# A change to a kernel

A Trainium2 kernel in Tile. Each change is traced through the code before it is run; then its result is given, and at the end why.

## The inputs

From the reference program:

~~~python
D_MODEL = 1024
BATCH = 1
SEQ = 1024
DEPTH = 2
A_GROUPS = 8
A_GROUP_DIM = 64
A_CHUNK = 128
B_HEADS = 8
B_HEAD_DIM = 64
B_KV_GROUPS = 2
B_HPG = B_HEADS // B_KV_GROUPS
CMP_BLOCK = 32
CMP_STRIDE = 16
CMP_HIDDEN = 128
SLC_BLOCK = 64
SLC_TOP_N = 16
WINDOW = 512
Q_BLOCK = 128
FORCED_SCORE = 1e4
REL_BUCKETS = 32
REL_MAX_DIST = 2048
CONV_WIDTH = 31
FFN_DIM = 2816
FFN_CONV_WIDTH = 3
LN_EPS = 1e-5
ALPHA = (2 * DEPTH) ** 0.25
BETA = (8 * DEPTH) ** -0.25
N_AB = (DEPTH + 1) // 2
N_C = DEPTH // 2
A_WIDTH = A_GROUPS * A_GROUP_DIM
B_WIDTH = B_HEADS * B_HEAD_DIM
KV_WIDTH = B_KV_GROUPS * B_HEAD_DIM
AB_IN_WIDTH = 2 * A_WIDTH + B_WIDTH + 6 * KV_WIDTH + 3 * B_HEADS
MIX_WIDTH = A_WIDTH + B_WIDTH
kernel_name = 'hybrid_gmlp_nsa_conformer_convffn_deepnorm'
_first_inputs = setup_inputs
_narrow_inputs = setup_inputs
~~~

The reference program's inputs, by name, type and shape:

~~~text
x: float32 [1, 1024, 1024]
rel_table: float32 [32, 8]
ab_w_in: float32 [1, 1024, 2328]
ab_sgu_ln_g: float32 [1, 512]
ab_sgu_ln_b: float32 [1, 512]
ab_sgu_w: float32 [1, 8, 128, 128]
ab_sgu_b: float32 [1, 8, 128]
ab_cmp_pe_k: float32 [1, 32, 64]
ab_cmp_w1_k: float32 [1, 2048, 128]
ab_cmp_w2_k: float32 [1, 128, 64]
ab_cmp_pe_v: float32 [1, 32, 64]
ab_cmp_w1_v: float32 [1, 2048, 128]
ab_cmp_w2_v: float32 [1, 128, 64]
ab_w_out: float32 [1, 1024, 1024]
c_w_in: float32 [1, 1024, 2048]
c_b_in: float32 [1, 2048]
c_dw_w: float32 [1, 31, 1024]
c_dw_b: float32 [1, 1024]
c_norm_g: float32 [1, 1024]
c_norm_b: float32 [1, 1024]
c_w_out: float32 [1, 1024, 1024]
ffn_w_up: float32 [2, 1024, 5632]
ffn_conv_w: float32 [2, 3, 5632]
ffn_conv_b: float32 [2, 5632]
ffn_w_down: float32 [2, 2816, 1024]
ln_mix_g: float32 [2, 1024]
ln_mix_b: float32 [2, 1024]
ln_ffn_g: float32 [2, 1024]
ln_ffn_b: float32 [2, 1024]
~~~

## The kernel

This version passes the check below.

~~~python
import math
from contextlib import ExitStack
import numpy as np
import concourse.bass as bass
import concourse.tile as tile
from concourse import mybir
from concourse._compat import with_exitstack
F32 = mybir.dt.float32
F32R = mybir.dt.float32r
I32 = mybir.dt.int32
AF = mybir.ActivationFunctionType
OP = mybir.AluOpType
PSUM = bass.MemoryType.PSUM
D = 1024
T = 1024
H = 512
ALPHA = (2 * 2) ** 0.25
EPS = 1e-5
NPAIR = 22
KG = [(0, 8), (8, 16), (16, 22)]
FW = 1152
F2W = 256
VEC = {}
_n = 0
for _name, _w in (("cbin", 16), ("dww", 248), ("dwb", 8), ("cng", 8), ("cnb", 8),
                  ("fw0", 132), ("fb0", 44), ("fw1", 132), ("fb1", 44)):
    VEC[_name] = (_n, _w)
    _n += _w
NVEC = _n
@with_exitstack
def trunk_kernel(ctx, tc, xt, wab, wv, w280, wst, sgub, sgulg, sgulb, pe_k, pe_v, w1k, w1v, w2k, w2v,
                 relt, oneh, ident_in, wout, cwin, cwout, wup, wdn, wlast, vecs, flag, lns, xn, out):
    nc = tc.nc
    pool = lambda name, **k: tc.tile_pool(name=name, bufs=1, reuse_waits="tile", **k)
    const = ctx.enter_context(tc.tile_pool(name="const", bufs=1))
    wp = ctx.enter_context(tc.tile_pool(name="wp", bufs=1))
    ap = ctx.enter_context(tc.tile_pool(name="ap", bufs=1))
    es = ExitStack()
    pe_ = ExitStack()
    ps = pe_.enter_context(pool("ps", space=PSUM))
    def A(tag, dtype=F32, shape=(128, 8, 512), name="A"):
        return ap.tile(list(shape), dtype, name=name, tag=tag, bufs=2)
    def W4(dtype, shape=(128, 1024), name="w", tag="wr"):
        return wp.tile(list(shape), dtype, name=name, tag=tag, bufs={"wr": 3, "wh": 3, "wl": 3}[tag])
    def pss(name="s", shape=(128, 512)):
        return ps.tile(list(shape), F32, name=name, tag="s", bufs=4)
    def psb(name="b", shape=(128, 1024)):
        return ps.tile(list(shape), F32, name=name, tag="b", bufs=2)
    def split(hi, lo, src, leng=None):
        nc.scalar.activation(hi, src, AF.Copy)
        (leng or nc.vector).tensor_tensor(lo, src, hi.bitcast(F32), op=OP.subtract)
    def wload(src, n=1024, leng=None):
        raw = W4(F32, name="wraw")
        wh = W4(F32R, name="wh", tag="wh")
        wl = W4(F32R, name="wl", tag="wl")
        nc.sync.dma_start(raw[:, :n], src)
        nc.scalar.activation(wh[:, :n], raw[:, :n], AF.Copy)
        for c0 in range(0, n, 512):
            c = slice(c0, min(n, c0 + 512))
            (leng or nc.gpsimd).tensor_tensor(wl[:, c], raw[:, c], wh[:, c].bitcast(F32), op=OP.subtract)
        return wh, wl
    def mm3(out_, ah, al, bh, bl, first, last):
        nc.tensor.matmul(out_, ah, bl, start=first, stop=False)
        nc.tensor.matmul(out_, al, bh, start=False, stop=False)
        nc.tensor.matmul(out_, ah, bh, start=False, stop=last)
    def mtile(out_, w, xh, xl, kn=8):
        wh, wl = w
        for k in range(kn):
            s = slice(k * 128, (k + 1) * 128)
            mm3(out_, wh[:, s], wl[:, s], xh[:, k, :], xl[:, k, :], k == 0, k == kn - 1)
    XT = {}
    def load_x(h):
        xh, xl = XT[h] = A("xh", F32R, name="XTh"), A("xl", F32R, name="XTl")
        raw = xp.tile([128, 8, 512], F32, name="xraw", bufs=2)
        cuts = (0, 2, 4, 6, 8) if h else (0, 1, 2, 3, 4, 6, 8)
        for k0, k1 in zip(cuts, cuts[1:]):
            k = slice(k0, k1)
            nc.sync.dma_start(raw[:, k, :], xt[h, :, k, :])
            split(xh[:, k, :], xl[:, k, :], raw[:, k, :])
            yield
    def rev(t_, a, n):
        return t_[:, a + n - 1:(a - 1 if a else None):-1]
    def rstd_of(mv, tmp):
        nc.vector.tensor_scalar(tmp[:, 0:1], mv[:, 1:2], EPS, None, op0=OP.add)
        nc.gpsimd.tensor_tensor(tmp[:, 1:2], tmp[:, 0:1], half, op=OP.pow)
        return tmp[:, 1:2]
    half4 = const.tile([128, 4], F32, name="half4")
    nc.gpsimd.memset(half4, -0.5)
    half = half4[:, 0:1]
    uT = A("z", F32, (128, 4, 1024), name="uT")
    def u_tile(m, w, h):
        p = pss("pu")
        mtile(p, w, *XT[h])
        nc.scalar.activation(uT[:, m, h * H:(h + 1) * H], p, AF.Gelu_apprx_tanh)
    xs = ExitStack()
    xp = xs.enter_context(pool("xraw"))
    x0 = load_x(0)
    wu = [(W4(F32, name="wraw"), W4(F32R, name="wh", tag="wh"), W4(F32R, name="wl", tag="wl")) for _ in range(2)]
    for c0 in (0, 512):
        for m in range(2):
            raw, wh, wl = (t_[:, c0:c0 + 512] for t_ in wu[m])
            nc.sync.dma_start(raw, wab[m][:, c0:c0 + 512])
            split(wh, wl, raw, nc.gpsimd if m else None)
            next(x0)
    for h in range(2):
        for _ in x0 if h == 0 else load_x(1):
            pass
        p = [pss("pu") for _ in range(2)]
        for k in range(8):
            s = slice(k * 128, (k + 1) * 128)
            for m in range(2):
                wh, wl = wu[m][1:]
                xh, xl = (t_[:, k, :] for t_ in XT[h])
                nc.tensor.matmul(p[m], wh[:, s], xh, start=k == 0, stop=False)
                nc.tensor.matmul(p[m], wl[:, s], xh, start=False, stop=False)
                nc.tensor.matmul(p[m], wh[:, s], xl, start=False, stop=k == 7)
        for m in range(2):
            nc.scalar.activation(uT[:, m, h * H:(h + 1) * H], p[m], AF.Gelu_apprx_tanh)
    xs.close()
    ident = const.tile([128, 128], F32, name="ident")
    vec = const.tile([128, NVEC], F32, name="vec")
    V = {n: vec[:, o:o + w] for n, (o, w) in VEC.items()}
    flg = const.tile([128, 1], F32, name="flg")
    def col(n, i):
        return V[n][:, i:i + 1]
    fd = tc.dram_tile([8, FW + F2W], F32, name="fd")
    mixd = tc.dram_tile([8, 128, 1024], F32, name="mixd")
    def tables():
        nc.sync.dma_start(ident, ident_in)
        nc.sync.dma_start(vec, vecs)
        nc.sync.dma_start(flg, flag)
        with pool("tab") as tp:
            rt = tp.tile([33, 8], F32, name="rt")
            nc.sync.dma_start(rt, relt)
            oh = tp.tile([33, FW + F2W], F32, name="oh")
            nc.sync.dma_start(oh, oneh)
            for c0 in range(0, FW + F2W, 512):
                c1 = min(c0 + 512, FW + F2W)
                p = pss("ptab")
                nc.tensor.matmul(p[:8, :c1 - c0], rt, oh[:, c0:c1], start=True, stop=True)
                fs = tp.tile([8, 512], F32, name="fs", bufs=2)
                nc.vector.tensor_scalar(fs[:, :c1 - c0], p[:8, :c1 - c0], -1.0, None, op0=OP.mult)
                nc.sync.dma_start(fd[:, c0:c1], fs[:, :c1 - c0])
    with pool("gm") as gp:
        for m in range(2, 4):
            w = wload(wab[m])
            for h in range(2):
                u_tile(m, w, h)
        wvh = gp.tile([128, 8, 512], F32R, name="wvh")
        wvl = gp.tile([128, 8, 512], F32R, name="wvl")
        for c in range(4):
            raw = W4(F32, (128, 2, 512), name="wvraw")
            nc.sync.dma_start(raw, wv[c])
            split(wvh[:, 2 * c:2 * c + 2, :], wvl[:, 2 * c:2 * c + 2, :], raw, nc.gpsimd)
        wsr = W4(F32, (128, 8, 128), name="wsr")
        nc.sync.dma_start(wsr, wst)
        nc.gpsimd.affine_select(wsr, wsr, pattern=[[0, 8], [1, 128]], compare_op=OP.is_ge, fill=0.0, base=0,
                                channel_multiplier=-1)
        wsh = gp.tile([128, 8, 128], F32R, name="wsh")
        wsl = gp.tile([128, 8, 128], F32R, name="wsl")
        split(wsh, wsl, wsr)
        bT_s = gp.tile([128, 4, 128], F32, name="bTs")
        nc.sync.dma_start(bT_s, sgub)
        lg = gp.tile([128, 512], F32, name="lg")
        lb = gp.tile([128, 512], F32, name="lb")
        for t_, s_ in ((lg, sgulg), (lb, sgulb)):
            nc.sync.dma_start(t_, bass.AP(tensor=s_.tensor, offset=s_.offset, ap=[[0, 128], [1, 512]]))
        tables()
        for c in range(8):
            h, tt = divmod(c, 4)
            xh, xl = XT[h]
            ts = slice(tt * 128, (tt + 1) * 128)
            p = pss("pv")
            for k in range(8):
                mm3(p, xh[:, k, ts], xl[:, k, ts], wvh[:, k, :], wvl[:, k, :], k == 0, k == 7)
            vg = gp.tile([128, 512], F32, name="vg", bufs=2)
            nc.scalar.activation(vg, p, AF.Gelu_apprx_tanh)
            st = gp.tile([128, 6], F32, name="vst", bufs=2)
            mv = gp.tile([128, 2], F32, name="vmv", bufs=2)
            tm = gp.tile([128, 2], F32, name="vtm", bufs=2)
            nc.vector.bn_stats(st, vg)
            nc.vector.bn_aggr(mv, st)
            r = rstd_of(mv, tm)
            nc.vector.tensor_scalar(vg, vg, mv[:, 0:1], r, op0=OP.subtract, op1=OP.mult)
            nc.gpsimd.tensor_tensor(vg, vg, lg, op=OP.mult)
            nc.gpsimd.tensor_tensor(vg, vg, lb, op=OP.add)
            vh = gp.tile([128, 512], F32R, name="vh", bufs=2)
            vl = gp.tile([128, 512], F32R, name="vl", bufs=2)
            split(vh, vl, vg)
            pg = psb("pg", (128, 4, 256))
            for pr in range(4):
                s = slice(pr * 128, (pr + 1) * 128)
                mm3(pg[:, pr, :], vh[:, s], vl[:, s], wsh[:, 2 * pr:2 * pr + 2, :], wsl[:, 2 * pr:2 * pr + 2, :],
                    True, True)
            cs = slice(c * 128, (c + 1) * 128)
            at = gp.tile([128, 4, 128], F32, name="at", bufs=1)
            for hf in range(2):
                r_ = slice(hf * 64, hf * 64 + 64)
                nc.vector.tensor_tensor(at[r_], pg[r_, :, hf * 128:(hf + 1) * 128], bT_s[r_], op=OP.add)
            nc.vector.tensor_tensor(at, at, uT[:, :, cs], op=OP.mult)
            nc.sync.dma_start(mixd[:4, :, cs].rearrange("m p t -> p m t"), at)
    kp = es.enter_context(pool("kv"))
    vcc = kp.tile([128, 2, 128], F32R, name="vcc")
    nc.gpsimd.memset(vcc.bitcast(F32)[64:], 0.0)
    gates = kp.tile([128, 8, 24], F32, name="gates")
    KS = {}
    for n in "sw":
        KS[n] = kp.tile([128, 2, 2, 1088 if n == "s" else 1024], F32R, name="K" + n)
    KX = KS["s"]
    KC, KS["s"] = KX[:, :, :, :64], KX[:, :, :, 64:]
    with pool("cmp") as cp:
        K2 = {}
        for m, pe in ((4, pe_k), (5, pe_v)):
            k2 = K2[m] = cp.tile([128, 2, 2, 1074], F32R, name=f"k2{m}")
            nc.gpsimd.memset(k2[:, :, :, 1057:].bitcast(F32), 0.0)
            w = wload(wab[m])
            per = cp.tile([128, 32], F32, name="per")
            nc.sync.dma_start(per, pe)
            for g in range(2):
                split(k2[:, 0, g, 1025:1057], k2[:, 1, g, 1025:1057], per)
            for h in range(2):
                p = pss("pk")
                mtile(p, w, *XT[h])
                c0 = h * H
                a, b = slice(0, 64), slice(64, 128)
                split(k2[a, 0, 0, c0 + 1:c0 + 513], k2[a, 1, 0, c0 + 1:c0 + 513], p[a])
                split(k2[b, 0, 1, c0:c0 + 512], k2[b, 1, 1, c0:c0 + 512], p[b])
                kf = k2.bitcast(F32)
                lo = max(c0, 1)
                nc.sync.dma_start(kf[b, :, 0, lo:c0 + 512], kf[a, :, 0, lo + 1:c0 + 513])
                if h == 1:
                    nc.sync.dma_start(kf[b, :, 0, H:H + 1], kf[a, :, 0, H + 1:H + 2])
                nc.sync.dma_start(kf[a, :, 1, c0 + 1:c0 + 513], kf[b, :, 1, c0:c0 + 512])
        def keys(i, n):
            w = wload(wab[6 + i])
            K = KS[n]
            for h in range(2):
                p = pss("pk")
                mtile(p, w, *XT[h])
                cs = slice(h * H, (h + 1) * H)
                for g in range(2):
                    a = slice(g * 64, g * 64 + 64)
                    b = slice(64 - g * 64, 128 - g * 64)
                    split(K[a, g, 0, cs], K[a, g, 1, cs], p[a])
                    nc.sync.dma_start(K.bitcast(F32)[b, g, :, cs], K.bitcast(F32)[a, g, :, cs])
        w2t = A("z", F32R, (128, 2, 2, 128), name="w2")
        W2 = {}
        for m, w2 in ((4, w2k), (5, w2v)):
            W2[m] = w2h, w2l = w2t[:, m - 4, 0], w2t[:, m - 4, 1]
            raw = W4(F32, (128, 128), name="w2r")
            nc.sync.dma_start(raw, w2)
            split(w2h, w2l, raw)
        keys(0, "s")
        HID = {}
        for m, w1 in ((4, w1k), (5, w1v)):
            k2 = K2[m]
            p = pss("ph")
            for half_ in range(2):
                wh, wl = wload(w1[half_])
                for i in range(8):
                    rp = half_ * 8 + i
                    s = slice(i * 128, (i + 1) * 128)
                    e = 1 + 2 * rp
                    rh = k2[:, 0, :, e:e + 1041:16]
                    rl = k2[:, 1, :, e:e + 1041:16]
                    mm3(p[:, :132], wh[:, s], wl[:, s], rh, rl, rp == 0, rp == 15)
            bias = cp.tile([128, 1], F32, name="cb", bufs=2)
            nc.vector.tensor_copy(bias, p[:, 64:65])
            hid = cp.tile([128, 2, 64], F32, name="hid")
            nc.scalar.activation(hid, p[:, :132].rearrange("p (g c) -> p g c", c=66)[:, :, :64], AF.Gelu_apprx_tanh,
                                 bias=bias)
            hh = cp.tile([128, 2, 64], F32R, name=f"hh{m}")
            hl = cp.tile([128, 2, 64], F32R, name=f"hl{m}")
            split(hh, hl, hid)
            HID[m] = hh, hl
        keys(1, "w")
        for m, w2 in ((4, w2k), (5, w2v)):
            hh, hl = HID[m]
            w2h, w2l = W2[m]
            p = pss("pc")
            if m == 4:
                mm3(p[:, :128], w2h, w2l, hh, hl, True, True)
                pv_ = p[:, :128].rearrange("p (g c) -> p g c", c=64)
                split(KC[:, :, 0, :], KC[:, :, 1, :], pv_)
            else:
                for g in range(2):
                    mm3(p[:64, g * 64:(g + 1) * 64], hh[:, g, :], hl[:, g, :], w2h[:, :64], w2l[:, :64], True, True)
                    split(vcc[:64, g, :64], vcc[:64, g, 64:], p[:64, g * 64:(g + 1) * 64])
    kp = es.enter_context(pool("kv2"))
    VT = kp.tile([128, 8, 2, 2, 128], F32R, name="VT")
    with pool("qk") as qp:
        wsth = qp.tile([128, 8, 280], F32R, name="w280h")
        wstl = qp.tile([128, 8, 280], F32R, name="w280l")
        QS = {}
        for h in range(2):
            QS[h] = A("xh" if h else "z", F32R, name="QS")
            for m in range(4):
                w = wload(wab[8 + m])
                p = pss("pq")
                mtile(p, w, *XT[h])
                ql = qp.tile([128, 512], F32R, name="ql")
                for e in range(2):
                    a = slice(e * 64, e * 64 + 64)
                    q_ = QS[h][a, 2 * m + e, :]
                    nc.scalar.activation(q_, p[a], AF.Copy, scale=-0.125)
                    nc.vector.scalar_tensor_tensor(ql[a], p[a], -0.125, q_.bitcast(F32), op0=OP.mult, op1=OP.subtract)
                for e in range(2):
                    a = slice(e * 64, e * 64 + 64)
                    b = slice(64 - e * 64, 128 - e * 64)
                    nc.sync.dma_start(QS[h].bitcast(F32)[b, 2 * m + e, :], ql.bitcast(F32)[a])
                if h == 0:
                    c = slice(2 * m, 2 * m + 2)
                    raw = W4(F32, (128, 2, 280), name="wraw")
                    nc.sync.dma_start(raw, w280[m])
                    split(wsth[:, c, :], wstl[:, c, :], raw, nc.gpsimd)
            xh, xl = XT[h]
            for tt in range(4):
                c = 4 * h + tt
                ts = slice(tt * 128, (tt + 1) * 128)
                p = pss("pv")
                for k in range(8):
                    mm3(p[:, :280], xh[:, k, ts], xl[:, k, ts], wsth[:, k, :], wstl[:, k, :], k == 0, k == 7)
                pv_ = p[:, :256].rearrange("p (s g d) -> p s g d", s=2, g=2)
                split(VT[:, c, :, :, :64], VT[:, c, :, :, 64:], pv_)
                nc.scalar.activation(gates[:, c, :], p[:, 256:280], AF.Tanh, scale=0.5)
                nc.vector.tensor_scalar(gates[:, c, :], gates[:, c, :], 1.0, 0.5, op0=OP.add, op1=OP.mult)
    Z = {}
    ST = {}
    def product(lhs, src, kn, done, banks=None):
        for dh in range(2):
            p = banks() if banks and dh == 0 else [psn("d", "pd") for _ in range(4)]
            for b in range((kn + 1) // 2):
                nb = min(2, kn - 2 * b)
                wh, wl = wload(src(dh, b)[:, :nb * 512], nb * 512)
                for tt in range(4):
                    ts = slice(tt * 128, (tt + 1) * 128)
                    for i in range(nb):
                        k = 2 * b + i
                        h_, l_ = lhs(k)
                        s = slice(i * 512, (i + 1) * 512)
                        mm3(p[tt], h_[:, ts], l_[:, ts], wh[:, s], wl[:, s], k == 0, k == kn - 1)
                    if 2 * b + 2 >= kn:
                        done(tt, dh, p[tt])
                yield
    def into(h, first, last):
        z = Z[h]
        if last:
            st = ST[h] = (fp if h else const).tile([128, 4, 2, 6], F32, name="st")
        def f(tt, dh, p):
            zs = z[:, tt, dh * 512:(dh + 1) * 512]
            if first:
                nc.vector.scalar_tensor_tensor(zs, zs, ALPHA, p, op0=OP.mult, op1=OP.add)
            else:
                nc.vector.tensor_tensor(zs, zs, p, op=OP.add)
            if last:
                nc.vector.bn_stats(st[:, tt, dh, :], zs)
        return f
    def mixed(h, m_):
        for k in range(8):
            if h:
                raw = tmp("mraw")
                nc.sync.dma_start(raw, mixd[k, :, H:])
            elif k % 2 == 0:
                raws = W4(F32, (128, 2, 512), name="mraw")
                nc.sync.dma_start(raws, mixd[k:k + 2, :, :H].rearrange("m p t -> p m t"))
            split(*m_[k], raw if h else raws[:, k % 2], None if h else nc.gpsimd)
            if k % 2:
                yield
    def out_proj(h, m_, banks=None):
        Z[h] = A("z", F32, (128, 4, 1024), name="Z")
        for tt in range(4):
            nc.sync.dma_start(Z[h][:, tt, :], xn[h, :, tt, :])
        return product(lambda k: m_[k], lambda dh, b: wout[dh * 4 + b], 8, into(h, True, True), banks)
    def go_banks():
        b = [psb("pd", (128, 2, 512)) for _ in range(2)]
        return [b[i // 2][:, i % 2] for i in range(4)]
    def late(qi):
        if qi == 0:
            mh, ml = A("xh", F32R, name="MTh"), A("xl", F32R, name="MTl")
            m0.extend((mh[:, k, :], ml[:, k, :]) for k in range(8))
            LATE.append(mixed(0, m0))
            next(LATE[0])
            next(LATE[0])
        elif qi == 1:
            for _ in LATE[0]:
                pass
        else:
            if len(LATE) == 1:
                LATE.append(out_proj(0, m0, go_banks))
            next(LATE[1])
    m0 = []
    LATE = []
    pe_.close()
    ps = es.enter_context(pool("ps1", space=PSUM))
    with pool("att") as tp:
        units = [(h, m, qi) for h in range(2) for m in range(4) for qi in range(4)]
        TB = {}
        PT = {}
        def tables_of(h, m):
            nb = 512 * (h + 1)
            B = []
            bcm = tp.tile([128, 2, 120], F32, name="bcm", bufs=2)
            nc.gpsimd.memset(bcm[:, :, :57], 1e30)
            for e in range(2):
                hd = 2 * m + e
                b_ = W4(F32, (128, 1152), name="B")
                nc.sync.dma_start(b_[:, 128:128 + nb], bass.AP(tensor=fd.tensor, offset=fd.offset + hd * (FW + F2W),
                                                               ap=[[1, 128], [1, nb]]))
                B.append(b_)
                nc.gpsimd.tensor_copy(bcm[:, e, 57:88], b_[:, 128:609:16])
                if h == 1:
                    nc.gpsimd.tensor_copy(bcm[:, e, 88:120], b_[:, 624:1121:16])
                    nc.sync.dma_start(b_[:, :128], bass.AP(tensor=fd.tensor, offset=fd.offset + hd * (FW + F2W) + FW,
                                                           ap=[[1, 128], [1, 128]]))
            return B, bcm
        def front(u):
            h, m, qi = units[u]
            g = m // 2
            if qi == 0:
                TB[h, m] = tables_of(h, m)
            B, bcm = TB[h, m]
            qb = 4 * h + qi
            n = 128 * (qb + 1)
            nn = min(n, 512)
            k0 = n - nn
            far = qb >= 4
            nw = 640 if far else nn
            slot = (("xh", "xl", "", "z", "xl"), ("xh", "xl", "", "z", "xl", "z"))[h]
            slot = slot[u % len(slot)] if u < 30 else ("", "z")[u - 30]
            if slot:
                P = A(slot, F32, (128, 2, 1792), name="P")
            else:
                P = tp.tile([128, 2, 1792], F32, name="P")
            nc.gpsimd.memset(P[:, :, 1728:], 0.0)
            mx = tp.tile([128, 2, 3], F32, name="mx", bufs=4)
            sm = tp.tile([128, 2, 3], F32, name="sm", bufs=4)
            for e in range(2):
                hd = 2 * m + e
                q_ = QS[h][:, hd, qi * 128:(qi + 1) * 128]
                def ttr(dst, src, tab, mi, init=1e30):
                    nc.vector.tensor_tensor_reduce(dst, src, tab, 1.0, init, op0=OP.add, op1=OP.min,
                                                   accum_out=mx[:, e, mi:mi + 1])
                def logits(o, K, a, b):
                    nc.tensor.matmul(o, q_, K[:, 0, a:b], start=True, stop=False)
                    nc.tensor.matmul(o, q_, K[:, 1, a:b], start=False, stop=True)
                def ex(i, o, ln_, mi):
                    nc.scalar.activation(P[:, e, o:o + ln_], P[:, e, o:o + ln_], AF.Exp, bias=mx[:, e, mi:mi + 1],
                                         scale=-1.0, accum_out=sm[:, e, i:i + 1])
                Ls = psb("Ls")
                s0, n1 = (0, 512) if qb == 7 else (64, n) if qb < 3 else (544 - n // 2, n // 2 - 32)
                if qb == 7:
                    logits(Ls[:, :512], KS["s"][:, g], 0, 512)
                else:
                    logits(Ls[:, s0 - 64:s0 + n1], KX[:, g], 0, 64 + n1)
                if n > n1:
                    logits(Ls[:, s0 + n1:s0 + n], KS["s"][:, g], n1, n)
                ttr(P[:, e, :n], Ls[:, s0:s0 + n], rev(B[e], 128, n), 1)
                ex(1, 0, n, 1)
                Lw = psb("Lw")
                logits(Lw[:, :nn], KS["w"][:, g], k0, k0 + nn)
                if far:
                    logits(Lw[:, 512:640], KS["w"][:, g], k0 - 128, k0)
                Lc = Ls[:, s0 - 64:s0]
                if qb == 7:
                    Lc = Lw[:, 640:704]
                    logits(Lc, KC[:, g], 0, 64)
                ttr(P[:, e, 1024:1024 + nw], Lw[:, :nw], rev(B[e], 128 + nn - nw, nw), 2)
                ttr(P[:, e, 1664:1728], Lc, rev(bcm[:, e, :], 8 * qb, 64), 0)
                ex(2, 1024, nw, 2)
                ex(0, 1664, 64, 0)
            nc.vector.tensor_scalar(sm, sm, 1e-30, None, op0=OP.max)
            nc.vector.reciprocal(sm, sm)
            nc.vector.tensor_tensor(sm, sm, gates[:, qb, 6 * m:6 * m + 6].rearrange("p (e b) -> p e b", e=2),
                                    op=OP.mult)
            if qb == 0:
                nc.vector.tensor_scalar(sm[:, :, 0:1], sm[:, :, 0:1], flg, None, op0=OP.mult)
            for i, o, ln_ in ((1, 0, n), (2, 1024, nw), (0, 1664, 64)):
                for e in range(2):
                    nc.gpsimd.tensor_scalar(P[:, e, o:o + ln_], P[:, e, o:o + ln_], sm[:, e, i:i + 1], 0.0,
                                            op0=OP.mult, op1=OP.add)
            PT[u] = P
        def back(u):
            h, m, qi = units[u]
            g = m // 2
            qb = 4 * h + qi
            k0 = max(0, 128 * (qb + 1) - 512)
            nn = 128 * (qb + 1) - k0
            P = PT.pop(u)
            tiles = [(kt * 128, 128, VT[:, kt, 0, g, :]) for kt in range(qb + 1)]
            tiles += [(1024 + i * 128, 128, VT[:, k0 // 128 + i, 1, g, :]) for i in range(nn // 128)]
            if qb >= 4:
                tiles.append((1536, 128, VT[:, k0 // 128 - 1, 1, g, :]))
            tiles.append((1664, 128, vcc[:, g, :]))
            O = ps.tile([128, 256], F32, name="O", bufs=1)
            for i0 in range(0, len(tiles), 2):
                grp = tiles[i0:i0 + 2]
                pt = ps.tile([128, 2, 256], F32, name="pt", bufs=3)
                for j, (o, kn, _) in enumerate(grp):
                    for e in range(2):
                        nc.tensor.transpose(pt[:, j, e * 128:(e + 1) * 128], P[:, e, o:o + kn], ident)
                pth = W4(F32R, (128, 2, 256), name="pth", tag="wh")
                ptl = W4(F32R, (128, 2, 256), name="ptl", tag="wl")
                ng = len(grp)
                split(pth[:, :ng], ptl[:, :ng], pt[:, :ng])
                for j, (o, kn, v_) in enumerate(grp):
                    f, l = i0 + j == 0, i0 + j == len(tiles) - 1
                    nc.tensor.matmul(O, v_, pth[:, j], start=f, stop=False)
                    nc.tensor.matmul(O, v_, ptl[:, j], start=False, stop=l)
                if u >= 30 and i0 == 6:
                    late(2)
            osb = tp.tile([128, 256], F32, name="osb", bufs=2)
            nc.scalar.activation(osb, O, AF.Copy)
            osw = tp.tile([128, 128], F32, name="osw", bufs=2)
            nc.sync.dma_start(osw[0:64], osb[64:128, 0:128])
            nc.sync.dma_start(osw[64:128], osb[0:64, 128:256])
            qs_ = slice(qb * 128, (qb + 1) * 128)
            nc.gpsimd.tensor_tensor(osw[0:64], osb[0:64, 0:128], osw[0:64], op=OP.add)
            nc.gpsimd.tensor_tensor(osw[64:128], osb[64:128, 128:256], osw[64:128], op=OP.add)
            nc.sync.dma_start(mixd[4 + m, :, qs_], osw)
        ahead = 0
        for u in range(32):
            front(u)
            if u >= 30:
                continue
            if u >= ahead:
                back(u - ahead)
            if u == 28:
                late(0)
        for u in range(30 - ahead, 30):
            back(u)
        late(1)
        for u in range(30, 32):
            back(u)
    es.close()
    fp = ctx.enter_context(pool("ffn"))
    ps = ctx.enter_context(pool("ps2", space=PSUM))
    def tmp(name, w=512, bufs=4):
        return fp.tile([128, w], F32, name=name, tag="t", bufs=bufs)
    def psn(tag, name, shape=(128, 512)):
        return ps.tile(list(shape), F32, name=name, tag=tag, bufs={"u": 2, "d": 4, "c": 2}[tag])
    def rstd4(mv):
        t_ = fp.tile([128, 2, 4], F32, name="r4")
        nc.vector.tensor_scalar(t_[:, 0], mv[:, :, 1], EPS, None, op0=OP.add)
        nc.gpsimd.tensor_tensor(t_[:, 1], t_[:, 0], half4, op=OP.pow)
        return t_[:, 1]
    def affine(i):
        g = [fp.tile([128, 1024], F32, name="gb", tag="nrm", bufs=2) for _ in range(2)]
        for k in range(2):
            s_ = lns[2 * i + k]
            nc.sync.dma_start(g[k], bass.AP(tensor=s_.tensor, offset=s_.offset, ap=[[0, 128], [1, 1024]]))
        return g
    def normed(h, tt, gb, pieces=1):
        mv = fp.tile([128, 2], F32, name="mv", bufs=2)
        nc.vector.bn_aggr(mv, ST[h][:, tt])
        r = rstd_of(mv, fp.tile([128, 3], F32, name="tm", bufs=2))
        w = D // pieces
        for i in range(pieces):
            c = slice(i * w, i * w + w)
            zt = Z[h][:, tt, c]
            nc.vector.scalar_tensor_tensor(zt, zt, mv[:, 0:1], gb[0][:, c], op0=OP.subtract, op1=OP.mult)
            nc.vector.scalar_tensor_tensor(zt, zt, r, gb[1][:, c], op0=OP.mult, op1=OP.add)
            yield zt
    def norm(h, gb):
        xh, xl = XT[h] = A("xh", F32R, name="XTh"), A("xl", F32R, name="XTl")
        mv = fp.tile([128, 4, 2], F32, name="mv4")
        for tt in range(4):
            nc.vector.bn_aggr(mv[:, tt], ST[h][:, tt])
        r = rstd4(mv)
        for tt in range(4):
            ts = slice(tt * 128, (tt + 1) * 128)
            n_ = Z[h][:, tt]
            nc.vector.scalar_tensor_tensor(n_, n_, mv[:, tt, 0:1], gb[0], op0=OP.subtract, op1=OP.mult)
            nc.vector.scalar_tensor_tensor(n_, n_, r[:, tt:tt + 1], gb[1], op0=OP.mult, op1=OP.add)
            for k0 in (0, 4):
                p = psn("c", "pn", (128, 4, 128))
                for k in range(4):
                    nc.tensor.transpose(p[:, k, :], n_[:, (k0 + k) * 128:(k0 + k + 1) * 128], ident)
                split(xh[:, k0:k0 + 4, ts], xl[:, k0:k0 + 4, ts], p)
            yield
    bg = []
    def pump(k):
        for _ in range(min(k, len(bg))):
            bg.pop(0)()
    def go(gen, n=10 ** 6, rate=0):
        for _ in range(n):
            if next(gen, 1):
                break
            pump(rate)
    hal = fp.tile([128, 44, 2], F32, name="halo")
    cor = fp.tile([128, 44, 2], F32, name="cor")
    def ffn(h, l, tail=None):
        xh, xl = XT[h]
        z = Z[h]
        cw = V[f"fw{l}"].rearrange("p (m k) -> p m k", k=3)
        cb = f"fb{l}"
        if h == 1:
            cor2 = tmp("cor2")[:, :44]
            nc.vector.tensor_tensor(cor[:, :, 0], hal[:, :, 1], cw[:, :, 1], op=OP.mult)
            nc.vector.tensor_tensor(cor2, hal[:, :, 0], cw[:, :, 0], op=OP.mult)
            nc.vector.tensor_tensor(cor[:, :, 0], cor[:, :, 0], cor2, op=OP.add)
            nc.vector.tensor_tensor(cor[:, :, 1], hal[:, :, 1], cw[:, :, 0], op=OP.mult)
            for i in range(2):
                nc.vector.tensor_tensor(cor[:, :, i], cor[:, :, i], V[cb], op=OP.add)
        prod = {}
        def up(j):
            acc = []
            for e in range(2):
                mt = 2 * j + e
                w = wload(wup[l, mt])
                p = psn("u", "pu")
                mtile(p, w, xh, xl)
                a = tmp("acc")
                nc.scalar.activation(a[:, 2 * h:], p[:, 2 * h:], AF.Identity, scale=cw[:, mt, 2:3], bias=col(cb, mt))
                for i in range(2 * h):
                    nc.scalar.activation(a[:, i:i + 1], p[:, i:i + 1], AF.Identity, scale=cw[:, mt, 2:3],
                                         bias=cor[:, mt, i:i + 1])
                nc.vector.scalar_tensor_tensor(a[:, 1:], p[:, :511], cw[:, mt, 1:2], a[:, 1:], op0=OP.mult, op1=OP.add)
                nc.vector.scalar_tensor_tensor(a[:, 2:], p[:, :510], cw[:, mt, 0:1], a[:, 2:], op0=OP.mult, op1=OP.add)
                if h == 0:
                    nc.vector.tensor_copy(hal[:, mt, :], p[:, 510:512])
                acc.append(a)
                if e == 0:
                    nc.scalar.activation(a, a, AF.Gelu_apprx_tanh)
                    yield
            nc.gpsimd.tensor_tensor(acc[0], acc[0], acc[1], op=OP.mult)
            hi = fp.tile([128, 512], F32R, name="ph", tag="p", bufs=18)
            lo = fp.tile([128, 512], F32R, name="pl", tag="p", bufs=18)
            split(hi, lo, acc[0], nc.gpsimd)
            prod[j] = (hi, lo)
            yield
        def down_last(tail):
            rh, rl = A("xh", F32R, (128, 4, 1024), name="RH"), A("xl", F32R, (128, 4, 1024), name="RL")
            rz = A("z", F32R, (128, 4, 1024), name="RZ")
            parts = [(rh[:, i], rl[:, i]) if i < 4 else (rz[:, i - 4], rz[:, i - 2]) for i in range(6)]
            for i, (wh, wl) in enumerate(parts):
                raw = W4(F32, name="wraw")
                nc.sync.dma_start(raw[:, :1024], wlast[i])
                split(wh, wl, raw[:, :1024], nc.gpsimd)
                yield
            done = into(h, False, True)
            for tt in range(4):
                ts = slice(tt * 128, (tt + 1) * 128)
                for dh in range(2):
                    s = slice(dh * 512, (dh + 1) * 512)
                    p = psn("d", "pd")
                    for k, (wh, wl) in enumerate(parts):
                        ah, al = prod[16 + k]
                        mm3(p, ah[:, ts], al[:, ts], wh[:, s], wl[:, s], k == 0, k == 5)
                    done(tt, dh, p)
                tail(tt)
                yield
        def down(gi):
            j0, j1 = KG[gi]
            return product(lambda k: prod[j0 + k], lambda dh, b: wdn[l, gi * 8 + dh * 4 + b], j1 - j0,
                           into(h, gi == 0, gi == 2))
        done = 0
        for gi, (j0, j1) in enumerate(KG):
            top = min(j1 + 1, NPAIR)
            if tail and gi == 2:
                last = down_last(tail)
            while done < top:
                for _ in up(done):
                    yield
                    if tail and gi == 2 and done < 20:
                        next(last)
                done += 1
            yield from last if tail and gi == 2 else down(gi)
    tails = fp.tile([128, 8, 30], F32, name="tails")
    for n_ in ("cbin", "cng", "cnb"):
        nc.vector.tensor_scalar(V[n_], V[n_], 0.5, None, op0=OP.mult)
    hb, hng, hnb = V["cbin"], V["cng"], V["cnb"]
    CV = {}
    def conv_in(h):
        xh, xl = XT[h]
        dww = V["dww"].rearrange("p (m k) -> p m k", k=31)
        CV[h] = []
        def taps(ht, j):
            c = []
            def first():
                c.append(psn("c", "cacc"))
                nc.scalar.activation(c[0], ht[:, 30:], AF.Identity, scale=dww[:, j, 30:31], bias=col("dwb", j))
            def tap(k):
                def f():
                    nc.vector.scalar_tensor_tensor(c[0] if k else ht[:, :H], ht[:, k:k + H], dww[:, j, k:k + 1],
                                                   c[0], op0=OP.mult, op1=OP.add)
                return f
            return [first] + [tap(k) for k in range(29, -1, -1)]
        for j in range(8):
            ht = fp.tile([128, 30 + H], F32, name="ht", bufs=8)
            p = psn("u", "pca")
            mtile(p, wload(cwin[2 * j]), xh, xl)
            nc.scalar.activation(ht[:, 30:], p, AF.Identity, scale=0.5, bias=hb[:, 2 * j:2 * j + 1])
            yield
            p = psn("u", "pcg")
            mtile(p, wload(cwin[2 * j + 1]), xh, xl)
            th = tmp("th")
            nc.scalar.activation(th, p, AF.Tanh, scale=0.5, bias=hb[:, 2 * j + 1:2 * j + 2])
            nc.vector.scalar_tensor_tensor(ht[:, 30:], th, 1.0, ht[:, 30:], op0=OP.add, op1=OP.mult)
            if h == 0:
                nc.gpsimd.memset(ht[:, :30], 0.0)
                nc.gpsimd.tensor_copy(tails[:, j, :], ht[:, H:])
            else:
                nc.gpsimd.tensor_copy(ht[:, :30], tails[:, j, :])
            CV[h].append(ht)
            bg.extend(taps(ht, j))
            yield
    SC = {}
    def conv_norm(h):
        cv = CV[h]
        sh, sl = SC[h] = A("xh", F32R, name="Sh"), A("xl", F32R, name="Sl")
        for tt in range(4):
            ts = slice(tt * 128, (tt + 1) * 128)
            st = fp.tile([128, 2, 6], F32, name="cst")
            pz = []
            for i in range(2):
                p = psn("d", "pz")
                pz.append(p)
                for k in range(4):
                    nc.tensor.transpose(p[:, k * 128:(k + 1) * 128], cv[4 * i + k][:, ts], ident)
                nc.vector.bn_stats(st[:, i, :], p)
            mv = fp.tile([128, 2], F32, name="mv", bufs=2)
            nc.vector.bn_aggr(mv, st)
            tm = fp.tile([128, 3], F32, name="tm", bufs=2)
            r = rstd_of(mv, tm)
            nc.vector.scalar_tensor_tensor(tm[:, 2:3], mv[:, 0:1], -1.0, r, op0=OP.mult, op1=OP.mult)
            n_ = fp.tile([128, 1024], F32, name="nrm", tag="nrm", bufs=2)
            for i in range(2):
                nc.scalar.activation(n_[:, i * 512:(i + 1) * 512], pz[i], AF.Identity, scale=r, bias=tm[:, 2:3])
            for k0 in (0, 4):
                p = psn("c", "pn", (128, 4, 128))
                for k in range(4):
                    nc.tensor.transpose(p[:, k, :], n_[:, (k0 + k) * 128:(k0 + k + 1) * 128], ident)
                th = n_[:, k0 * 128:k0 * 128 + 512].rearrange("p (k t) -> p k t", k=4)
                for i in range(4):
                    k = k0 + i
                    nc.scalar.activation(p[:, i, :], p[:, i, :], AF.Identity, scale=hng[:, k:k + 1], bias=hnb[:, k:k + 1])
                nc.scalar.activation(th, p, AF.Tanh)
                nc.vector.scalar_tensor_tensor(th, th, 1.0, p, op0=OP.add, op1=OP.mult)
                split(sh[:, k0:k0 + 4, ts], sl[:, k0:k0 + 4, ts], th, nc.gpsimd)
            yield
    def conv_out(h):
        sh, sl = SC[h]
        return product(lambda k: (sh[:, k, :], sl[:, k, :]), lambda dh, b: cwout[dh * 4 + b], 8, into(h, True, True))
    def final(h, gb):
        def f(tt):
            n = 2 if h else 1
            for i, n_ in enumerate(normed(h, tt, gb, n)):
                w = D // n
                nc.sync.dma_start(out[h * H + tt * 128:h * H + (tt + 1) * 128, i * w:i * w + w], n_)
        return f
    def mix(gen, other, k):
        for i, _ in enumerate(gen):
            go(other, k if isinstance(k, int) else k[i])
    O0 = LATE[1]
    m1 = [[fp.tile([128, 512], F32R, name="mt", tag="p", bufs=18) for _ in range(2)] for k in range(8)]
    for _ in mixed(1, m1):
        go(O0, 1)
    g0 = affine(0)
    go(O0)
    O1 = out_proj(1, m1)
    mix(norm(0, g0), O1, 2)
    go(O1)
    F00 = ffn(0, 0)
    mix(norm(1, g0), F00, 1)
    go(F00, 56)
    F10 = ffn(1, 0)
    go(F10, 2)
    g1 = affine(1)
    go(F00)
    mix(norm(0, g1), F10, 1)
    go(F10, 4)
    go(conv_in(0), rate=4)
    go(F10, 40, rate=5)
    pump(10 ** 6)
    mix(conv_norm(0), F10, [3, 3, 2, 2])
    g2 = affine(2)
    go(conv_out(0))
    mix(norm(0, g2), F10, 1)
    F01 = ffn(0, 1)
    go(F01, 2)
    g1 = affine(1)
    go(F10)
    mix(norm(1, g1), F01, 1)
    go(F01, 4)
    go(conv_in(1), rate=4)
    go(F01, 40, rate=5)
    pump(10 ** 6)
    mix(conv_norm(1), F01, [3, 3, 2, 2])
    g2 = affine(2)
    go(conv_out(1))
    mix(norm(1, g2), F01, 1)
    g3 = affine(3)
    F11 = ffn(1, 1, final(1, g3))
    go(F01)
    for tt in range(4):
        final(0, g3)(tt)
        go(F11, 2)
    go(F11)
def _bucket_rows():
    dist = np.arange(1024)
    me = 16
    nf = np.maximum(dist, me).astype(np.float32)
    large = me + (np.log(nf / np.float32(me)) / np.float32(math.log(2048 / me)) * np.float32(32 - me)).astype(np.int32)
    bucket = np.where(dist < me, dist, np.minimum(large, 31))
    f = np.zeros((33, FW + F2W), np.float32)
    for i in range(FW):
        d_ = i - 127
        f[bucket[d_] if 0 <= d_ < 1024 else 32, i] = 1.0
    for i in range(F2W):
        d_ = 385 + i
        f[bucket[d_] if d_ < 512 else 32, FW + i] = 1.0
    return f
def _layout(inputs):
    g = {k: np.asarray(v) for k, v in inputs.items()}
    c = np.ascontiguousarray
    def mt(w):
        k, n = w.shape
        return c(w.reshape(k // 128, 128, n // 128, 128).transpose(2, 1, 0, 3).reshape(n // 128, 128, k))
    def nt(w):
        k, n = w.shape
        if k % 256:
            w, k = np.concatenate([w, np.zeros((128, n), w.dtype)]), k + 128
        return c(w.reshape(k // 256, 2, 128, n // 512, 512).transpose(3, 0, 2, 1, 4).reshape(-1, 128, 1024))
    def pv(a):
        return a.reshape(-1, 128).T
    a = {}
    x = g["x"][0]
    a["xt"] = c(x.T.reshape(8, 128, 2, 512).transpose(2, 1, 0, 3))
    w = g["ab_w_in"][0]
    cols = np.concatenate([np.arange(0, 512), np.arange(1536, 1664), np.arange(1664, 1792), np.arange(1792, 1920),
                           np.arange(2048, 2176), np.arange(1024, 1536)])
    a["wab"] = mt(w[:, cols])
    a["wv"] = c(w[:, 512:1024].reshape(4, 2, 128, 512).transpose(0, 2, 1, 3))
    n280 = np.concatenate([np.arange(1920, 2048), np.arange(2176, 2304), np.arange(2304, 2328)])
    a["w280"] = c(w[:, n280].reshape(4, 2, 128, 280).transpose(0, 2, 1, 3))
    a["wst"] = c(g["ab_sgu_w"][0].transpose(2, 0, 1))
    sb = g["ab_sgu_b"][0].reshape(4, 2, 1, 128)
    a["sgub"] = c(np.broadcast_to(sb, (4, 2, 64, 128)).transpose(1, 2, 0, 3).reshape(128, 4, 128))
    a["sgulg"] = c(g["ab_sgu_ln_g"][0])
    a["sgulb"] = c(g["ab_sgu_ln_b"][0])
    for n in "kv":
        pe = g[f"ab_cmp_pe_{n}"][0].T
        a[f"pe_{n}"] = c(np.concatenate([pe, np.concatenate([pe[:, 1:], pe[:, 31:]], 1)], 0))
        a[f"w1{n}"] = c(g[f"ab_cmp_w1_{n}"][0].reshape(2, 8, 128, 128).transpose(0, 2, 1, 3).reshape(2, 128, 1024))
        w2 = g[f"ab_cmp_w2_{n}"][0]
        a[f"w2{n}"] = c(np.concatenate([w2, w2], 1))
    rt = g["rel_table"]
    a["relt"] = c(np.concatenate([rt, np.full((1, 8), -1e30, rt.dtype)], 0))
    a["oneh"] = _bucket_rows()
    a["ident_in"] = np.eye(128, dtype=np.float32)
    a["wout"] = nt(g["ab_w_out"][0])
    ci = g["c_w_in"][0]
    inter = np.arange(2048).reshape(2, 8, 128).transpose(1, 0, 2).reshape(-1)
    a["cwin"] = mt(ci[:, inter])
    a["cwout"] = nt(g["c_w_out"][0])
    fi = np.arange(5632).reshape(2, 22, 128).transpose(1, 0, 2).reshape(-1)
    a["wup"] = np.stack([mt(g["ffn_w_up"][l][:, fi]) for l in range(2)])
    dn = np.zeros((2, 24, 128, 1024), np.float32)
    for l in range(2):
        for gi, (j0, j1) in enumerate(KG):
            w = nt(g["ffn_w_down"][l][j0 * 128:j1 * 128])
            n = len(w) // 2
            for dh in range(2):
                dn[l, gi * 8 + dh * 4:gi * 8 + dh * 4 + n] = w[dh * n:dh * n + n]
    a["wdn"] = dn
    a["wlast"] = c(g["ffn_w_down"][1][KG[2][0] * 128:].reshape(6, 128, 1024))
    vec = {"cbin": pv(g["c_b_in"][0][inter]), "dwb": pv(g["c_dw_b"][0]),
           "dww": g["c_dw_w"][0].reshape(31, 8, 128).transpose(2, 1, 0).reshape(128, 248),
           "cng": pv(g["c_norm_g"][0]), "cnb": pv(g["c_norm_b"][0])}
    for l in range(2):
        vec[f"fw{l}"] = g["ffn_conv_w"][l][:, fi].reshape(3, 44, 128).transpose(2, 1, 0).reshape(128, 132)
        vec[f"fb{l}"] = pv(g["ffn_conv_b"][l][fi])
    a["vecs"] = c(np.concatenate([vec[n] for n in VEC], 1))
    a["flag"] = (np.arange(128) >= 31).astype(np.float32).reshape(128, 1)
    a["lns"] = np.stack([g[f"ln_{n}_{p}"][l] for l in range(2) for n in ("mix", "ffn") for p in "gb"])
    a["xn"] = c(x.reshape(2, 4, 128, 1024).transpose(0, 2, 1, 3))
    return a
def kernel(**inputs):
    import concourse.bacc as _bacc
    from concourse.bass_utils import run_bass_kernel_spmd as _run
    nc = _bacc.Bacc("TRN2", target_bir_lowering=False, num_devices=1)
    arrays = _layout(inputs)
    args = {n: nc.dram_tensor(n, a.shape, mybir.dt.from_np(a.dtype), kind="ExternalInput").ap() for n, a in arrays.items()}
    out = nc.dram_tensor("out_0_dram", (T, D), F32, kind="ExternalOutput").ap()
    with tile.TileContext(nc, schedule_with_timeline_sim=True) as tc:
        trunk_kernel(tc, **args, out=out)
    r = _run(nc, [arrays], core_ids=[0])
    return r.results[0]["out_0_dram"].reshape(1, T, D)
~~~

## The check

Each version is built for the chip and then run in the instruction-level simulator with its race detector on. The run must end, and the outputs must be finite and agree with the reference within bounds. A version can fail by a data race, a semaphore race, a deadlock, NaN or inf, wrong values, a read of memory that it has not written, or a refusal by the build. The simulator fills memory that was never written with NaN and refuses most reads of bytes that still belong to an earlier tile. Tile gives a tile its slot at its first write; tiles of one tag take their slots in the order in which the code first writes them, while other ready work may be reordered; a deadlock over slots is found when the kernel is built.

## Change 1, to the kernel above

~~~diff
--- before.py
+++ after.py
@@ -566,6 +566,7 @@
         for tt in range(4):
             nc.vector.bn_aggr(mv[:, tt], ST[h][:, tt])
         r = rstd4(mv)
+        yield
         for tt in range(4):
             ts = slice(tt * 128, (tt + 1) * 128)
             n_ = Z[h][:, tt]
@@ -758,7 +759,7 @@
     g0 = affine(0)
     go(O0)
     O1 = out_proj(1, m1)
-    mix(norm(0, g0), O1, 2)
+    mix(norm(0, g0), O1, [1, 2, 2, 2, 1])
     go(O1)
     F00 = ffn(0, 0)
     mix(norm(1, g0), F00, 1)
~~~

### Trace

1. The diff in order.
   - Hunk 1: `norm` gains a bare `yield` after `r = rstd4(mv)`. It adds no instruction; each `norm` now yields five times, not four. Live across it are `mv4`, `r4` and the still unwritten XTh/XTl tiles (tags "xh", "xl").
   - Hunk 2: `mix(norm(0, g0), O1, 2)` becomes `[1, 2, 2, 2, 1]`. It affects how O1's steps (PSUM tag "d", tags "wr", "wh", "wl") interleave with `norm`.

2. Hunk 1, live values. Could another call take `mv4` or `r4` during the new pause? Both are allocated only in `norm` and `rstd4`, and no two `norm` generators run at once. `r` was already held over four yields. This closes.

3. Hunk 2, index and count. `mix` takes `k[i]` for i = 0..4, and the list has five entries. The sum is 8, and O1 is a `product` with kn = 8: 2 dh × 4 b = 8 yields, as 4 × 2 gave before. O1's "d" tiles share no tag with `norm`'s "c" tiles. Z[1] is allocated and loaded when `out_proj` is called, before `norm(0, g0)` runs. This closes.

4. The other calls of `norm` pass the integer 1, so each now advances its FFN generator five steps. How long is an FFN without `tail`? Each `up(j)` yields twice.
   - gi = 0: 9 ups give 18, and `down(0)` gives 8: 26.
   - gi = 1: ups to j = 16 give 16, and `down(1)` gives 8: 50.
   - gi = 2: ups 17..21 give 10: 60; `down(2)` with kn = 6 gives 2 × 3 = 6: 66.

5. F00. `mix(norm(1, g0), F00, 1)` gives 5 and `go(F00, 56)` reaches 61, formerly 60. Step 61 is the first trip of `down(2)`: `[psn("d", "pd") for _ in range(4)]` takes all four "d" buffers with sums left open. Does something need "d" before F00 resumes? `go(F10, 2)` runs up(0), which uses "u"; `affine(1)` uses "nrm"; then `go(F00)` finishes the sums. `hal` is complete since all 22 ups ended by step 60. Tag "p" holds 12 tiles of F00 and 2 of F10, under 18. Its ST[0] is allocated at that step, after `norm(0, g0)` read the former one. This closes.

6. F10. The count is 2 from `go(F10, 2)`, 5 from `mix(norm(0, g1), F10, 1)` (7), 4 more (11), then 40 (51). Before the change the last figure was 50, the end of `down(1)`. Step 51 stops inside up(17), holding one "t" tile; `pump` and `conv_norm` use no "t", so the pause itself is harmless.

7. `mix(conv_norm(0), F10, [3, 3, 2, 2])` moves F10 to 54, 57, 59 and 61. Do the "pz" tiles meet open sums? Step 61 comes after tt = 3, so all "pz" tiles are written earlier and their readers do not depend on F10. But 61 again opens `down(2)`: b = 0 of dh = 0 writes four "pd" tiles, k = 0 and 1 of 6, and yields. `done` is called only at b = 2, when `2 * b + 2 >= kn`. All four "d" slots are therefore held.

8. Next in code come `g2 = affine(2)` and `go(conv_out(0))`. `conv_out` runs a whole `product` with `banks=None`, asking four "d" tiles in dh = 0. `psn` gives "d" four buffers in all. They free only after F10's b = 1 and b = 2 matmuls and the `done` reads, which are first traced in `mix(norm(0, g2), F10, 1)`.

9. Could the scheduler run F10's remaining steps first? Each needs its own `wload`. Tags "wh" and "wl" have three buffers, with first writes in code order. `conv_out` asks eight weight pairs before F10's next one. Its first three fill the slots and wait for matmuls; those matmuls wait for "d"; the fourth pair waits for a "wh" slot. F10's b = 1 pair stands behind all eight. So "d" waits on F10, F10 on "wh"/"wl", and those on "d". The cycle does not depend on timing.

10. Remaining places. F01 gains steps likewise: 2 + 5 + 4 + 40 + 10 = 61 before `conv_out(1)`, the same shape again. F11 gains no `norm` partner. The Trainium skill's PSUM page gives 8 banks per partition; u 2, d 4 and c 2 take them all, so no spare bank loosens the cycle.

11. Weighing: hunk 2 is balanced, but the extra yield shifts F10 from 60 to 61 and leaves four open accumulators across a complete `conv_out`. No value or race fault precedes it, since a slot cycle is found at build. The forecast is a deadlock.

Verdict before the run: it deadlocks (chance of passing: 4 in 100).

### Result

The version deadlocked.

~~~text
DeadlockException: Deadlock detected!
Tile pd_12414 (needed by I-12425, InstMatmult from kernel.py::63) is waiting for a slot of tag 'd' of pool 'ps2' (bufs=4); all of that tag's slots are held by pd_12374, pd_12375, pd_12376, pd_12377.
Tile wh_12512 (needed by I-12515, InstActivation from kernel.py::57) is waiting for a slot of tag 'wh' (without tag= or offset=, a tile's tag is its name) of pool 'wp' (bufs=3); all of that tag's slots are held by wh_12419, wh_12450, wh_12481.
Tile gb_13015 (needed by I-13017, InstDMACopy from kernel.py::550) is waiting for a slot of tag 'nrm' of pool 'ffn' (bufs=2); all of that tag's slots are held by gb_12409, gb_12410.
Tile wraw_12616 (needed by I-12619, InstDMACopy from kernel.py::56) is waiting for a slot of tag 'wr' of pool 'wp' (bufs=3); all of that tag's slots are held by wraw_12511, wraw_12554, wraw_12585.
If the tiles on a line above must be live at the same time, raise bufs= for their tag or give some of them another tag.
  line 886, in kernel: with tile.TileContext(nc, schedule_with_timeline_sim=True) as tc:
~~~

## Trying a fix

Steps 7 to 9 found it: `pd_12414` is `conv_out(0)`'s, `pd_12374` to `pd_12377` are F10's open sums of step 61, and `wh_12512` is the fourth pair. The bare `yield` set it off. Each later fixed count must absorb one step, F01's included.

~~~diff
--- before.py
+++ after.py
@@ -764,5 +764,5 @@
     F00 = ffn(0, 0)
     mix(norm(1, g0), F00, 1)
-    go(F00, 56)
+    go(F00, 55)
     F10 = ffn(1, 0)
     go(F10, 2)
@@ -770,5 +770,5 @@
     go(F00)
     mix(norm(0, g1), F10, 1)
-    go(F10, 4)
+    go(F10, 3)
     go(conv_in(0), rate=4)
     go(F10, 40, rate=5)
@@ -783,5 +783,5 @@
     go(F10)
     mix(norm(1, g1), F01, 1)
-    go(F01, 4)
+    go(F01, 3)
     go(conv_in(1), rate=4)
     go(F01, 40, rate=5)
~~~

F00 stops at 5 + 55 = 60. F10 and F01 reach 2 + 5 + 3 = 10 before `conv_in`, then 50, then 60 before `conv_out`, so no "d" sum is open there. The pause in `norm` and the O1 list stay. New is that the last `norm` partners end at 65 of 66 steps instead of 64; those steps use "d" and weight slots, while `norm` uses "c". A hidden second cycle seems unlikely. Chance of passing: 92 in 100.

The patched version passed the check.

The run confirms that the patched version builds and agrees with the reference; it was not run on a chip. The patch cures the fault and keeps both the new `yield` and the O1 list. It gives up one FFN step before each of three later points. "Each later fixed count must absorb one step" is too strong: one count per generator is enough, and by step 5 F00 needed none. No run tested a hunk alone.

## Why change 1 failed

The deciding rule is that first writes of one tag follow code order, and it comes from the check's statement. A `product` with `banks=None` paused between its first weight pair and `done` holds all four "d" slots. Here `conv_out(0)`, a whole `product`, stands next in the code. Its eight pairs come first in the "wh" and "wl" order, and those tags have three slots each, so the paused sums cannot be finished.

What protected these lines was the count of 60, the end of `up(21)` and one step short of `down(2)`.

On a chip. The build stops while the instructions are being ordered, so no program exists and nothing reaches a chip.

The trace in hindsight. Steps 7 to 9 decided it, and the run of the change bore them out.

One step is false. Step 2: "`r` was already held over four yields"; the last read of `r` precedes the fourth yield, so its value was needed across three. That does not affect the verdict.

The second place in step 10, F01 at 61 before `conv_out(1)`, recounts correctly but was never reached, since the build stops first. The patched version removes it as well: 2 + 5 + 3 + 40 + 10 = 60. No step rested on left-out lines.

To carry over. When a yield is added to a generator that paces another by fixed counts, recount where the paced one now stops. Check that it does not pause holding every slot of a PSUM tag that the next code needs, with its own next weights queued behind at least as many of that code's weight tiles as their tag has slots.
